# Hybrid attention block with window, forget-gated and memory heads, merged output

A Trainium2 kernel in raw Bass, and a series of changes to it. Each change is traced through the code, then its result is given.

The kernel runs separate engine programs whose order across engines comes only from hand-placed semaphores. SP loads weights into a ring of four `raw` slots, ACT writes their rounded high parts into `whi`, DVE writes the remainders into `wlo`, and PE multiplies both against split tokens, accumulating in PSUM. A group of heads takes `BODY_U` = 32 units, and ACT, DVE and PE walk these units in order, each running its own side steps inside them. In group 0 the side steps transpose and normalise `x`, turn the memory through DRAM, and compute the forget gate. One SBUF tensor, `group`, of 8192 columns is reused for `x`, memory, scratch, probabilities and results, so every reuse needs a semaphore between its old and new user.

## The inputs

The reference program's inputs, by name, type and shape:

~~~text
x: float32 [1, 256, 2048]
mem: float32 [1, 256, 2048]
norm_g: float32 [1, 2048]
mem_norm_g: float32 [1, 2048]
w_in: float32 [1, 2048, 18440]
b_forget: float32 [1, 8]
b_gate: float32 [1, 3, 2048]
rel_bias: float32 [32, 12]
q_norm_a: float32 [1, 128]
k_norm_a: float32 [1, 128]
q_norm_b: float32 [1, 128]
k_norm_b: float32 [1, 128]
q_norm_m: float32 [1, 256]
k_norm_m: float32 [1, 256]
w_mem_kv: float32 [1, 2048, 2048]
w_proj_a: float32 [1, 1536, 2048]
w_proj_b: float32 [1, 1024, 2048]
w_proj_m: float32 [1, 1024, 2048]
w_out: float32 [1, 2048, 2048]
~~~

## The kernel

This version passes the check below. Parts that the changes do not touch are left out, as marked.

~~~python
import math
import numpy as np
import concourse.bass as bass
from concourse import mybir
from concourse.alu_op_type import AluOpType as ALU
F32 = mybir.dt.float32
F32R = mybir.dt.float32r
ACT = mybir.ActivationFunctionType
AX = mybir.AxisListType
P = 128
D = 2048
S = 256
TT = S // P
KT = D // P
CW = 512
A_HEADS, B_HEADS, M_HEADS, HD, MD = 12, 8, 4, 128, 256
AW, BW, MW = A_HEADS * HD, B_HEADS * HD, M_HEADS * MD
B0 = 4 * AW
F0 = B0 + 4 * BW
M0 = F0 + B_HEADS
G0 = M0 + 2 * MW
EPS = 1e-6
MASKED = 1e30
LK = 4
X_COLS = (0, 256, 512, 1024, 1536, 2048)
U_X = (None, None, 1, 3, 5)
U_SUMX = ((4, 0, 1024), (6, 1024, 512), (7, 1536, 512)), ((3, 0, 1024), (5, 1024, 512), (7, 1536, 512))
UK = 2
RING = 4
CU = KT // UK
BODY_U = 4 * CU
PROJ_K = (MW // P, AW // P, BW // P)
MERGE_U = 3 * CU + sum(PROJ_K) // UK
M_GROUPS = MW // CW
A_GROUPS = AW // CW
B_GROUPS = BW // CW
AB_GROUPS = A_GROUPS + B_GROUPS
GROUPS = M_GROUPS + AB_GROUPS
LAST_M = M_GROUPS
NCH = D // CW
OZ_M, OZ_A, OZ_B = 0, PROJ_K[0], PROJ_K[0] + PROJ_K[1]
SEG = 3 * P
S_SCORES = 1
S_PV = 14
U_Z = (2, 3)
U_LOGITS = (3, 5)
U_PROBS = (4, 6)
U_OZ = (17, 18)
U_SQ = (10, 18)
U_NORM = (13, 21)
U_TURN = (15, 23)
U_SCALE = 22
U_BIAS = 28
U_CROW = (27, 28)
U_FORGET = (30, 31)
L_TURN = (11, 15)
U_PROBT = 9
U_PCOPY = 14
L_PROBT = 8
L_OZT = 13
L_MERGEDT = 6
U_OZT = 19
U_QSPLIT, U_KSPLIT, U_VSPLIT, U_PSPLIT = 24, 29, 30, 15
M_LATER = 3
U_SPLIT = (26, 27)
U_MERGEDT = 4
U_MERGED_SPLIT = (13, 14)
U_GAINS = 12
U_MEM_TURN = (8, 11, 14, 17)
U_MEM_SPLIT = (20, 21, 24, 25, 26, 27, 30, 31)
U_MEM_SQ = (11, 12)
U_LAST_MIX, U_LAST_TURN, L_LAST_TURN, U_LAST_SPLIT = (1, 2), 3, 5, (9, 10)
OUT_RUNS = ((0, 0, 12), (1, 0, 12), (0, 12, KT), (1, 12, KT), (2, 0, KT), (3, 0, KT))
OUT_UNITS = [(n, k) for n, k0, k1 in OUT_RUNS for k in range(k0, k1, UK)]
OUT_END = [max(s for s, (m, _) in enumerate(OUT_UNITS) if m == n) + 1 for n in range(D // CW)]
U_RESULT = ((15, 15), (18, 19), (26, 27))
U_STORE = (18, 21, 29)
U_V = (27, 28)
U_GATHER = (14, 17)
U_GATHER_LATER = ((8, 11), (13, 16))
def last_use(slot, n):
    return max(x for x in range(n) if x % RING == slot)
def fixed(n, value):
    return isinstance(n, int) and n == value
def hybrid_block(nc, x, mem, norm_g, mem_norm_g, w_in, b_forget, b_gate, rel_bias,
                 q_norm_a, k_norm_a, q_norm_b, k_norm_b, q_norm_m, k_norm_m,
                 w_mem_kv, w_proj_a, w_proj_b, w_proj_m, w_out, consts, onehot, out):
    def sb(name, shape, dt=F32):
        return nc.alloc_sbuf_tensor(name, shape, dt)
# ... lines 90 to 95 left out
    group = sb("group", [P, 8 * 1024])
    def part(at, n):
        return group[:, at:at + n]
    qT = part(0, 1024).rearrange("p (t b s) -> p t b s", t=TT, b=4)
    kT = part(1024, 1024).rearrange("p (i t b s) -> p t b i s", i=4, t=TT, b=4)
    v_sb = part(2048, 1024).rearrange("p (t c) -> p t c", t=TT)
    silz = part(3072, 1024).rearrange("p (t c) -> p t c", t=TT)
    qn = part(4096, 1024).rearrange("p (t c) -> p t c", t=TT)
    probs = part(5120, 4 * SEG).rearrange("p (h c) -> p h c", h=4)
    probs_m = part(5120, 1024).rearrange("p (h t c) -> p h t c", h=2, t=TT)
    bias = part(5120 + 4 * SEG, 4 * SEG).rearrange("p (h c) -> p h c", h=4)
    squares32 = part(5120 + 4 * SEG, 1024)
    prob_blocks = {"m": 4 * TT, "ab": 4 * 3}
    prob_flat = {k: part(5120, n * P) for k, n in prob_blocks.items()}
    prob_squares = {k: part(5120 + 4 * SEG, n * P) for k, n in prob_blocks.items()}
    prob_blocks["last"], prob_flat["last"], prob_squares["last"] = 4 * 3, prob_flat["ab"], part(0, 4 * SEG)
    oz_squares = part(5120, 1024)
    last_squares = part(2048, 1024)
    oz_landed = part(3 * 1024, 1024).rearrange("p (i t b s) -> p t b i s", i=4, t=TT, b=4)
    gx_rows = part(0, P)[0:KT]
    x_sb = part(2 * D, 2 * D).rearrange("p (t d) -> p t d", t=TT)
    split_q, split_k, split_v, split_p = ([o[:, at:at + 4].rearrange("p k s -> p (k s)") for o in ozT]
                                          for at in (12, 16, 20, 24))
    first_q, first_k = [q[:, 0:512] for q in split_q], split_k
    late_q = [m[:, 0:2].rearrange("p k s -> p (k s)") for m in mT]
    late_k = [m[:, 4:8].rearrange("p k s -> p (k s)") for m in mT]
    mem_sb = part(0, 2 * D).rearrange("p (t c) -> p t c", t=TT)
    mem_squares = part(5120, 1024)
    mem_landed = [part(at, 1024) for at in (2048, 3072, 5120, 3072)]
    waste = part(3 * D, D)
    fbT = part(6144, S)[0:2 * B_HEADS]
    cT = part(6144 + S, S)[0:B_HEADS]
    gates = [part(at, 1024).rearrange("p (t c) -> p t c", t=TT) for at in (4096, 1024, 2048)]
    merged, product = silz, qn
    gate_b = part(5120 + 4 * SEG, 3 * CW).rearrange("p (i c) -> p i c", i=3)
    res = [part(0, 1024), part(1024, 1024), part(5120, 1024), part(5120 + 4 * SEG, 1024)]
    res = [r.rearrange("p (t c) -> p t c", t=TT) for r in res]
    cst = sb("cst", [P, P + S + S])
    ident = cst[:, 0:P]
    tri = cst[:, P:P + S]
    causal = cst[:, P + S:P + 2 * S]
    oh = sb("oh", [33, SEG])
    rel = sb("rel", [33, A_HEADS])
    dvec = oh[0:A_HEADS, :]
# ... lines 140 to 149 left out
    half = sb("half", [P, 8])
    gx = sb("gx", [P, KT])
    gm = sb("gm", [P, KT])
    sqx = sb("sqx", [P, TT, 3])
    ssx = sb("ssx", [P, 4])
# ... lines 155 to 166 left out
    rel_dram = nc.dram_tensor("rel_by_distance", (A_HEADS, SEG), F32, kind="Internal").ap()
    crow_dram = nc.dram_tensor("forget_sums", (B_HEADS, S), F32, kind="Internal").ap()
    bias_dram = nc.dram_tensor("bias_tiles", (AB_GROUPS, P, 4, SEG), F32, kind="Internal").ap()
    turn_dram = [nc.dram_tensor(f"turned_{n}", (P, 4, 256), F32, kind="Internal").ap() for n in ("q", "k", "oz")]
    prob_dram = {k: nc.dram_tensor("turned_probs_" + k, (P, 4, n * 32), F32, kind="Internal").ap()
                 for k, n in prob_blocks.items()}
    means_dram = nc.dram_tensor("mem_means", (4, TT, 32), F32, kind="Internal").ap()
    mem_dram = [nc.dram_tensor(f"turned_mem_{c}", (P, 4, 256), F32, kind="Internal").ap() for c in range(4)]
    acc = [[nc.alloc_psum_tensor(f"acc{c}{t}", [P, CW], F32) for t in range(TT)] for c in range(2)]
    side = [nc.alloc_psum_tensor(f"side{i}", [P, CW], F32) for i in range(4)]
    x_banks = side + acc[1] + side[0:2]
    def x_bank(k):
        return (acc[1][0] if k == 1 else x_banks[k // 2])[:, k % 2 * S:k % 2 * S + S]
# ... lines 180 to 227 left out
    def x_cols(b):
        return slice(X_COLS[b], X_COLS[b + 1])
    block = nc.Block()
    with block as block:
        @block.sync
        def _(sp):
            sp.dma_start(ident, consts[:, 0:P]).then_inc(ident_in, 16)
            sp.dma_start(gx_rows, norm_g.rearrange("l (k p) -> (l k) p", p=P)).then_inc(g_in, 16)
            def load(view, col, k, slot):
                sp.dma_start(raw[:, slot], view[:, k:k + LK, bass.ds(col, CW)]).then_inc(load_in[slot], 16)
            def mem_half(i):
                cols = slice(i * D // 2, (i + 1) * D // 2)
                sp.dma_start(mem_sb[:, :, cols], mem_v[:, :, cols]).then_inc(mem_in[i], 16)
            def sp_x(b):
                sp.dma_start(x_sb[:, :, x_cols(b)], x_v[:, :, x_cols(b)]).then_inc(x_in[b], 16)
            def loads(chunks, u0, before, beside=None):
                i = 0
                for view, col, tiles in chunks:
                    for k in range(0, tiles, LK):
                        slot = i % RING
                        if i >= RING:
                            sp.wait_ge(lo_done, u0 + 2 * (i - RING) + 2)
                        elif before is not None:
                            sp.wait_ge(lo_done, u0 + 2 * (last_use(slot, before) - before) + 2)
                        if before is None and i == 0:
                            sp.dma_start(raw[:, 0, 1], view[:, 1, bass.ds(col, CW)]).then_inc(first_tile_in[1], 16)
                            sp_x(1)
                            sp.dma_start(raw[:, 0, UK:], view[:, UK:LK, bass.ds(col, CW)]).then_inc(load_in[0], 16)
                            sp_x(2)
                        elif before is None and i == 1:
                            sp.dma_start(raw[:, 1, 0:UK], view[:, k:k + UK, bass.ds(col, CW)])\
                              .then_inc(first_half_in, 16)
                            sp.dma_start(raw[:, 1, UK:], view[:, k + UK:k + LK, bass.ds(col, CW)])\
                              .then_inc(load_in[1], 16)
                            sp_x(3)
                        else:
                            load(view, col, k, slot)
                        if before is None and i == 2:
                            sp_x(4)
                        if before is None and i == 3:
                            sp.wait_ge(pre["gx"], 1)
                            mem_half(0)
                        if before is None and i == 5:
                            mem_half(1)
                            sp.dma_start(cst[:, P:], consts[:, P:]).then_inc(cst_in, 16)
                        if beside is not None:
                            beside(i)
                        i += 1
            def spread(dram, tile, signal):
                for i in range(4):
                    rows = slice(32 * i, 32 * i + 32)
                    sp.dma_start(dram[:, i].rearrange("(j p) n -> p j n", j=4),
                                 tile[rows].rearrange("p (j n) -> p j n", j=4)).then_inc(signal, 16)
            def gather(tile, dram, signal):
                sp.dma_start(tile, dram.rearrange("p i n -> p (i n)")).then_inc(signal, 16)
            def turn_write(norm, w):
                sp.wait_ge(turned, norm + 1)
                spread(turn_dram[w], squares32, turn_out)
            def turn_read(g, norm, w):
                sp.wait_ge(turn_out, 64 * norm + 64)
                if w and fixed(g, 0):
                    sp.wait_ge(pre["mem_turned"], 4)
                    sp.wait_ge(pre["summ"], TT)
# ... lines 291 to 293 left out
            def prob_turn(kind, a, i):
                if i == L_PROBT:
                    sp.wait_ge(prob_turned, a + 1)
                    spread(prob_dram[kind], prob_squares[kind], prob_out)
                if i == L_PROBT + 1:
                    sp.wait_ge(prob_out, 64 * a + 64)
                    gather(prob_squares[kind], prob_dram[kind], prob_in)
            def oz_turn(a, i):
                if i == L_OZT:
                    sp.wait_ge(oz_turned, a + 1)
                    spread(turn_dram[2], oz_squares, oz_out)
                if i == L_OZT + 1:
                    sp.wait_ge(oz_out, 64 * a + 64)
                    gather(part(3 * 1024, 1024), turn_dram[2], oz_in)
            def merged_turn(n, i):
                if i == L_MERGEDT:
                    sp.wait_ge(m_turned, n + 1)
                    spread(turn_dram[2], oz_squares, m_out)
                if i == L_MERGEDT + 1:
                    sp.wait_ge(m_out, 64 * n + 64)
                    gather(part(3 * 1024, 1024), turn_dram[2], m_in)
            def mem_write(c):
                sp.wait_ge(pre["mem_turned"], c + 1)
                spread(mem_dram[c], mem_squares, pre["mem_out"])
            def mem_read(c):
                sp.wait_ge(pre["mem_out"], 64 * (4 if c == 2 else c + 1))
                sp.wait_ge(pre["mem_turned"], 4 if c else 2)
                sp.wait_ge(pre["summ"], TT)
                if c == 3:
                    sp.wait_ge(pre["mT_lo"], 4)
                gather(mem_landed[c], mem_dram[c], pre[f"mem_back{c}"])
            def after_m(g):
                return isinstance(g, int) and 2 <= g <= LAST_M + 1
            def body(kind, g, b, u0, before):
                def beside(i):
                    if fixed(g, 0):
                        if i in (7, 8, 10):
                            mem_write((7, 8, 10).index(i))
                        if i == 10:
                            mem_read(0)
                    else:
                        prob_turn("m" if after_m(g) else "ab", g - 1, i)
                    if i == L_TURN[0]:
                        turn_write(2 * g, 0)
                    if i == L_TURN[0] + 1:
                        turn_read(g, 2 * g, 0)
                    if fixed(g, 0):
                        if i == 12:
                            mem_write(3)
                            mem_read(1)
                        if i == 13:
                            mem_read(2)
                    if i == L_TURN[1]:
                        turn_write(2 * g + 1, 1)
                        turn_read(g, 2 * g + 1, 1)
                        if fixed(g, 0):
                            mem_read(3)
                    if not fixed(g, 0):
                        oz_turn(g - 1, i)
                loads([(w, c, KT) for w, c in body_chunks(kind, b)], u0, before, beside)
            body("a", 0, 0, 0, None)
            for b in range(M_GROUPS):
# ... lines 356 to 359 left out
            with sp.Fori(A_GROUPS, AB_GROUPS) as b:
                body("b", b + M_GROUPS, b, ab0 + b * BODY_U, 2 * CU)
            def merge(n, first, u0, before):
                c = (n - first) * CW
                views = [(w_in_v[:, :, G0 + i * D:], KT) for i in (2, 0, 1)]
                views += [(w_pm, PROJ_K[0]), (w_pa, PROJ_K[1]), (w_pb, PROJ_K[2])]
                def beside(i):
                    if fixed(n, 0):
                        prob_turn("last", GROUPS - 1, i)
                        oz_turn(GROUPS - 1, i)
                    else:
                        merged_turn(n - 1, i)
# ... lines 372 to 422 left out
        def _(act):
            def hi(u0, s, lc, before=BODY_U):
                ld = s // 2
                slot = ld % RING
# ... lines 427 to 439 left out
                elif not fixed(u0, 0):
                    act.wait_ge(unit_used, u0 + last_use(s, before) - before + 1)
                act.activation(whi[:, s % RING], raw[:, slot, UK * (s % 2):UK * (s % 2) + UK], ACT.Copy)\
                   .then_inc(hi_done, 1)
# ... lines 444 to 448 left out
            def token_hi(k):
                act.wait_ge(pre["gx"], 1)
                act.wait_ge(pre["xT"], k // 2 + 1)
                act.activation(hT[0][:, k], x_bank(k), ACT.Copy, scale=gx[:, k:k + 1]).then_inc(pre["x_hi"], 1)
            def gather_bias(g, piece):
                c0, n, d0 = ((0, 2 * P, 0), (P, P, 2 * P))[piece]
                src = bass.AP(rel_dram.tensor, g * 4 * SEG + P - 1 + c0, [[SEG, 4], [-1, P], [1, n]])
                act.dma_start(bias_dram[g, :, :, d0:d0 + n].rearrange("p h c -> h p c"), src).then_inc(bias_out, 16)
            def beside_first(s):
                for i, (u, c0, n) in enumerate(U_SUMX[0]):
                    if s == u:
                        act.wait_ge(pre["xT"], (c0 + n) // 256)
                        xr = x_sb[:, 0, c0:c0 + n]
                        act.activation(xr, xr, ACT.Square, accum_out=sqx[:, 0, i:i + 1]).then_inc(pre["sumx0"], 1)
                if s in U_MEM_SQ:
                    t = U_MEM_SQ.index(s)
                    act.wait_ge(*(pre["summ"], t) if t else (pre["sumx1"], 3))
                    for i in range(2):
                        act.wait_ge(mem_in[i], 16)
                    act.activation(waste, mem_sb[:, t], ACT.Square, accum_out=ssx[:, 2 + t:3 + t])\
                       .then_inc(pre["summ"], 1)
                if s == 4:
                    with nc.allow_non_contiguous_dma(reason="eight columns, once"):
                        act.dma_start(wf[:], w_in_v[:, :, F0:F0 + B_HEADS]).then_inc(wf_in, 16)
                if s in U_MEM_SPLIT:
                    n = U_MEM_SPLIT.index(s)
                    c = n // 2
                    act.wait_ge(pre["gm"], 1)
                    act.wait_ge(pre[f"mem_back{c}"], 16)
                    landed = mem_landed[c].rearrange("p (i b u) -> p b i u", i=4, b=4)
                    for b in (n % 2 * 2, n % 2 * 2 + 1):
                        k = 4 * c + b
                        o = act.activation(mT[0][:, k].rearrange("p (i u) -> p i u", i=4), landed[:, b], ACT.Copy,
                                           scale=gm[:, k:k + 1])
                    o.then_inc(pre["mT_hi"], 1)
                if s == 12:
                    act.wait_ge(wf_in, 16)
                    act.activation(wf_hi, wf[:], ACT.Copy).then_inc(pre["wf_hi"], 1)
                if s == 20:
                    act.wait_ge(pre["vneg"], 1)
                    act.activation(ls[3][:], ls[2][:], ACT.Exp).then_inc(pre["e"], 1)
                if s == 11:
                    act.wait_ge(pre["dvec"], 1)
                    act.activation(dvec, side[2][0:A_HEADS, 0:SEG], ACT.Copy).then_inc(pre["dvec_sb"], 1)
                    act.wait_ge(pre["dvec_sb"], 1)
                    act.dma_start(rel_dram, dvec).then_inc(pre["dvec_out"], 16)
                if s == 22:
                    act.wait_ge(pre["u"], 1)
                    act.activation(ls[5][:], ls[4][:], ACT.Ln).then_inc(pre["ln"], 1)
                if s in U_GATHER:
                    if s == U_GATHER[0]:
                        act.wait_ge(pre["dvec_out"], 16)
                    gather_bias(0, U_GATHER.index(s))
                if s == 28:
                    act.wait_ge(pre["crow_sb"], 1)
                    act.dma_start(crow_dram, cT).then_inc(pre["crow_out"], 16)
            def beside_second(s):
                if s in U_CROW:
                    i = U_CROW.index(s)
                    act.wait_ge(*((turn_out, 64 * 4) if i else (oz_out, 64)))
                    act.wait_ge(pre["crow_out"], 16)
                    rows = crow_dram[4 * i:4 * i + 4].rearrange("(o h) c -> o h c", o=1)
                    act.dma_start((probs, bias)[i][:, :, 0:S], rows.to_broadcast([P, 4, S]))\
                       .then_inc(pre[f"crow_in{i}"], 16)
                if s == U_FORGET[1]:
                    keep_forget(0)
            def keep_forget(i):
                act.wait_ge(pre["fbias"], 2 * i + 2)
                act.dma_start(bias_dram[A_GROUPS + i], (probs, bias)[i]).then_inc(forget_out, 16)
            def square(kind, w, c, norm, t):
# ... lines 519 to 523 left out
                else:
                    act.wait_ge(turned, norm)
                r = t + (TT if kind == "m" and w else 0)
                act.activation(qn[:, t], acc[w][t][:], ACT.Square, scale=rsx[:, r:r + 1]).then_inc(squares, 1)
            def z_post(g, t):
# ... lines 529 to 569 left out
            def split_oz(k0, a, t):
                act.wait_ge(oz_in, 16 * a + 16)
                act.wait_ge(pre["fb"], 1)
                dst = ozT[0][:, bass.ds(k0, 4), t * P:(t + 1) * P].rearrange("p b (i s) -> p b i s", i=4)
                act.activation(dst, oz_landed[:, t], ACT.Copy).then_inc(oz_hi, 1)
# ... lines 575 to 606 left out
            def body(kind, g, b, lc, attn):
                u0 = g * BODY_U
                for s in range(BODY_U):
                    if attn is None and 0 < s < CU:
                        for k in (2 * s, 2 * s + 1):
                            token_hi(k)
                    hi(u0, s, lc)
                    if attn is None:
                        beside_first(s)
                    else:
                        if s in U_Z:
                            z_post(attn[1], U_Z.index(s))
                        attention(*attn, s)
                    if fixed(g, 2) and s == 0:
                        keep_forget(1)
                    if fixed(g, 1):
                        beside_second(s)
                        for i in range(1, A_GROUPS):
                            if s in U_GATHER_LATER[i - 1]:
                                gather_bias(i, U_GATHER_LATER[i - 1].index(s))
                    for w in range(2):
                        for t in range(TT):
                            if s == U_SQ[w] + t:
                                square(kind, w, 4 * g + w, 2 * g + w, t)
                    if s == U_SCALE:
                        scale_q(kind, g)
                    if kind == "m":
                        split_qkv(g, s)
                    else:
                        split_late(g, s)
                    if kind == "ab" and s == U_BIAS:
                        act.wait_ge(turn_out, 64 * (2 * g + 2))
                        if fixed(b, 0):
                            act.wait_ge(bias_out, 16 * 2)
                        else:
                            act.wait_ge(logits_done, 2 * g)
                        if fixed(b, 1):
                            act.wait_ge(bias_out, 16 * 2 * A_GROUPS)
                        act.dma_start(bias, bias_dram[bass.ds(b, 1)].rearrange("g p h c -> (g p) h c"))\
                           .then_inc(bias_in, 16)
            per = 2 * CU // RING
            body("ab", 0, 0, [0] * 4, None)
            body("m", 1, 0, [per] * 4, ("ab", 0, OZ_A))
            body("m", 2, 1, [2 * per] * 4, ("m", 1, OZ_M))
            body("ab", 3, 1, [3 * per] * 4, ("m", 2, OZ_M + 4))
            with act.Fori(2, AB_GROUPS) as b:
                body("ab", b + M_GROUPS, b, [(b + M_GROUPS) * per] * 4,
                     ("ab", b + M_GROUPS - 1, OZ_A + 4 * (b - 1)))
            m0 = GROUPS * BODY_U
            base = [GROUPS * per] * 4
            merge_l = [len(range(s, MERGE_U // 2, RING)) for s in range(RING)]
            def merged_split(n, t):
                act.wait_ge(m_in, 16 * n + 16)
                act.wait_ge(unit_used, (LAST_M + 1) * BODY_U)
                dst = mT[0][:, bass.ds(4 * n, 4), t * P:(t + 1) * P].rearrange("p b (i s) -> p b i s", i=4)
                act.activation(dst, oz_landed[:, t], ACT.Copy).then_inc(m_hi, 1)
            def merge(n, attn):
                lc = [base[s] + n * merge_l[s] for s in range(RING)]
                for s in range(MERGE_U):
                    hi(m0 + n * MERGE_U, s, lc, BODY_U if attn else MERGE_U)
                    if attn:
                        if s in U_Z:
                            z_post(attn[1], U_Z.index(s))
                        attention(*attn, s)
                    elif s in U_MERGED_SPLIT:
# ... lines 672 to 710 left out
        def _(dve):
            def lo(u0, s):
                if fixed(u0, 0) and s == 0:
                    for j in range(UK):
                        token_lo(j)
                        dve.wait_ge(*((hi_done, 1) if j else (pre["w_hi"], 1)))
                        dve.tensor_tensor(wlo[:, 0, j], raw[:, 0, j], whi[:, 0, j].bitcast(F32), ALU.subtract)\
                           .then_inc(lo_done if j else pre["w_lo"], 1)
                    return
                dve.wait_ge(hi_done, u0 + s + 1)
                dve.tensor_tensor(wlo[:, s % RING], raw[:, (s // 2) % RING, UK * (s % 2):UK * (s % 2) + UK],
                                  whi[:, s % RING].bitcast(F32), ALU.subtract).then_inc(lo_done, 1)
            def chain(name, n, ins):
                ins.then_inc(pre[name], 1)
                dve.wait_ge(pre[name], n)
            def token_squares(i, c0, n):
                dve.wait_ge(pre["xT"], (c0 + n) // 256)
                xr = x_sb[:, 1, c0:c0 + n]
                dve.tensor_tensor_reduce(out=xr, in0=xr, in1=xr, scale=1.0, scalar=0.0, op0=ALU.mult,
                                         op1=ALU.add, accum_out=sqx[:, 1, i:i + 1]).then_inc(pre["sumx1"], 1)
            def token_lo(k):
                dve.wait_ge(pre["gx"], 1)
                dve.wait_ge(pre["x_hi"], k + 1 if k < 2 else k // 2 * 2 + 2)
                dve.scalar_tensor_tensor(hT[1][:, k], x_bank(k), gx[:, k:k + 1], hT[0][:, k].bitcast(F32),
                                         ALU.mult, ALU.subtract).then_inc(pre["x_lo"], 1)
# ... lines 736 to 765 left out
            def silu(g, t):
                dve.wait_ge(z_tanh, 2 * g + t + 1)
                dve.scalar_tensor_tensor(silz[:, t], silz[:, t], 1.0, acc[1][t][:], ALU.add, ALU.mult)\
                   .then_inc(chunk_taken, 1)
            def logits(kind, a, step):
# ... lines 771 to 775 left out
                if fixed(a, 0):
                    dve.wait_ge(bias_in, 16)
                    dve.wait_ge(pre["mT_hi"], 8)
                    dve.wait_ge(pre["crow_out"], 16)
                else:
                    dve.wait_ge(bias_in, 16 * (a - M_GROUPS) + 16)
# ... lines 782 to 835 left out
            def split_oz(k0, a, t):
                dve.wait_ge(oz_hi, 2 * a + t + 1)
                hi, lo = (o[:, bass.ds(k0, 4), t * P:(t + 1) * P].rearrange("p b (i s) -> p b i s", i=4) for o in ozT)
                dve.tensor_tensor(lo, oz_landed[:, t], hi.bitcast(F32), ALU.subtract).then_inc(oz_lo, 1)
# ... lines 840 to 858 left out
            def low(pair, src):
                return dve.tensor_tensor(pair[1], src, pair[0].bitcast(F32), ALU.subtract)
            def split_late(g, s):
                if s == U_QSPLIT:
                    dve.wait_ge(mq_hi, g + 1)
                    low(first_q if fixed(g, 0) else late_q, part(512, 512)).then_inc(mq_lo, 1)
                if s == U_KSPLIT:
                    dve.wait_ge(mk_hi, g + 1)
                    low(first_k if fixed(g, 0) else late_k, part(1024, 1024)).then_inc(mk_lo, 1)
            def split_qkv(g, s):
                if s == U_QSPLIT:
                    dve.wait_ge(mq_hi, g + 1)
                    low(split_q, part(0, 1024)).then_inc(mq_lo, 1)
                if s == U_KSPLIT:
                    dve.wait_ge(mk_hi, g + 1)
                    low(split_k, part(1024, 1024)).then_inc(mk_lo, 1)
                if s == U_VSPLIT:
                    dve.wait_ge(mv_hi, g)
                    low(split_v, part(2048, 1024)).then_inc(mv_lo, 1)
# ... lines 878 to 883 left out
                o.then_inc(pre["fbias"], 1)
                dve.wait_ge(pre["fbias"], 2 * i + 1)
                for h in range(4):
                    hh = 4 * i + h
                    o = dve.scalar_tensor_tensor(tile[:, h, 0:2 * P], tile[:, h, 0:2 * P], ccol[:, 1, hh:hh + 1],
                                                 causal[:, 0:2 * P], ALU.subtract, ALU.add)
                o.then_inc(pre["fbias"], 1)
            def mem_turn(c):
                dve.wait_ge(mem_in[c // 2], 16)
                if c:
                    dve.wait_ge(pre["mem_out"], 64 * c)
                cols = slice(c * 512, (c + 1) * 512)
                for t in range(TT):
                    o = dve.transpose(mem_squares.rearrange("p (j b t s) -> p t b j s", j=4, b=4, t=TT)[:, t],
                                      mem_sb[:, t, cols].rearrange("p (b j s) -> p b j s", b=4, j=4))
                o.then_inc(pre["mem_turned"], 1)
            def beside_first(s):
                for i, (u, c0, n) in enumerate(U_SUMX[1]):
                    if s == u:
                        token_squares(i, c0, n)
                if s == 8:
                    dve.wait_ge(pre["sumx0"], 3)
                    dve.wait_ge(pre["sumx1"], 3)
                    dve.reduce_sum(ssx[:, 0:2], sqx[:], AX.X).then_inc(pre["sumx"], 1)
                    dve.wait_ge(pre["sumx"], 1)
                    dve.tensor_scalar(msx[:, 0:2], ssx[:, 0:2], 1.0 / D, EPS, ALU.mult, ALU.add)\
                       .then_inc(pre["meanx"], 1)
                if s == U_GAINS:
                    dve.wait_ge(pre["dvec"], 1)
                    dve.tensor_copy(gains[:], side[2][:, SEG:SEG + 8])
                    dve.tensor_copy(gm[:], side[2][:, SEG + 8:SEG + 8 + KT]).then_inc(pre["gm"], 1)
                    dve.wait_ge(pre["gm"], 1)
                    for i in range(AB_GROUPS):
                        c = 0 if i < A_GROUPS else 2
# ... lines 918 to 933 left out
                if s in U_MEM_SPLIT:
                    n = U_MEM_SPLIT.index(s)
                    c = n // 2
                    dve.wait_ge(pre["mT_hi"], n + 1)
                    landed = mem_landed[c].rearrange("p (i b u) -> p b i u", i=4, b=4)
                    for b in (n % 2 * 2, n % 2 * 2 + 1):
                        k = 4 * c + b
                        hi, lo_ = (m[:, k].rearrange("p (i u) -> p i u", i=4) for m in mT)
                        o = dve.scalar_tensor_tensor(lo_, landed[:, b], gm[:, k:k + 1], hi.bitcast(F32),
                                                     ALU.mult, ALU.subtract)
                    o.then_inc(pre["mT_lo"], 1)
# ... lines 945 to 952 left out
                        o = dve.scalar_tensor_tensor(ls[1][:, t], both[:, t, 1], rsx[:, t:t + 1], bf[:],
                                                     ALU.mult, ALU.add)
                    chain("vb", 1, o)
                    for t in range(TT):
                        o = dve.scalar_tensor_tensor(ls[0][:, t], both[:, t, 0], rsx[:, t:t + 1], ls[1][:, t],
                                                     ALU.mult, ALU.add)
                    chain("v0", 1, o)
                    chain("v1", 1, dve.tensor_scalar(ls[1][:], ls[0][:], -1.0, None, ALU.mult))
                    dve.tensor_tensor(ls[2][:], ls[0][:], ls[1][:], ALU.min).then_inc(pre["vneg"], 1)
                if s == 21:
                    dve.wait_ge(pre["e"], 1)
                    dve.tensor_scalar(ls[4][:], ls[3][:], 1.0, None, ALU.add).then_inc(pre["u"], 1)
                if s == 23:
                    dve.wait_ge(pre["ln"], 1)
                    chain("log1p", 1, dve.tensor_scalar(ls[1][:], ls[4][:], -1.0, None, ALU.add))
                    chain("log1p", 2, dve.tensor_tensor(ls[2][:], ls[3][:], ls[1][:], ALU.subtract))
                    chain("log1p", 3, dve.reciprocal(ls[6][:], ls[4][:]))
                    chain("log1p", 4, dve.tensor_tensor(ls[1][:], ls[2][:], ls[6][:], ALU.mult))
                    chain("log1p", 5, dve.tensor_tensor(ls[2][:], ls[1][:], ls[5][:], ALU.add))
                    chain("log1p", 6, dve.tensor_scalar(ls[6][:], ls[0][:], 0.0, None, ALU.min))
                    chain("log1p", 7, dve.tensor_tensor(ls[7][:], ls[6][:], ls[2][:], ALU.subtract))
                    dve.tensor_copy(ls[3][:], ls[7][:]).then_inc(pre["lf"], 1)
                if s == 26:
                    dve.wait_ge(pre["ccol"], 1)
                    dve.tensor_copy(ccol[:].rearrange("p t h -> p (t h)"), side[0][:, 0:TT * B_HEADS])\
                       .then_inc(pre["ccol_sb"], 1)
                    dve.tensor_copy(cT, side[1][0:B_HEADS, 0:S]).then_inc(pre["crow_sb"], 1)
            def beside_second(s):
                if s in U_FORGET:
                    i = U_FORGET.index(s)
                    dve.wait_ge(pre[f"crow_in{i}"], 16)
                    dve.wait_ge(pre["ccol_sb"], 1)
                    dve.wait_ge(cst_in, 16)
                    forget_bias(i)
            def body(kind, g, attn, b=None):
                u0 = g * BODY_U
                for s in range(BODY_U):
                    if attn is None and 0 < s < CU:
                        for k in (2 * s, 2 * s + 1):
                            token_lo(k)
                    lo(u0, s)
                    if s == (U_GAINS + 1 if fixed(g, 0) else 9) and kind == "ab":
                        if not fixed(g, 0):
                            dve.wait_ge(q_scaled, g)
                        dve.wait_ge(pre["gains"], 1)
                        dve.tensor_copy(gcur[:], gq[:, bass.ds(b, 1)]).then_inc(gains_set, 1)
                    if attn is None:
                        beside_first(s)
                    else:
                        for t in range(TT):
                            if s == U_Z[t] + 1:
                                silu(attn[1], t)
                        attention(*attn, s)
                    if fixed(g, 1):
                        beside_second(s)
                    for w in range(2):
                        if s == U_SQ[w] + 1:
                            norm_sums(g, 2 * g + w, kind)
                        for t in range(TT):
                            if s == U_NORM[w] + t:
                                normalise(kind, 2 * g + w, w, t)
                        if s == U_TURN[w]:
                            turn(g, 2 * g + w, w)
                    if kind == "m":
                        split_qkv(g, s)
                    else:
                        split_late(g, s)
                    if s in U_V:
                        t = U_V.index(s)
                        dve.wait_ge(unit_used, u0 + 3 * CU)
                        if attn is not None:
                            dve.wait_ge(pv_done, 2 * g)
                        else:
                            dve.wait_ge(pre["mT_hi"], 2)
                        r = t + (TT if kind == "m" else 0)
                        dve.tensor_scalar(v_sb[:, t], acc[0][t][:], rsx[:, r:r + 1], None, ALU.mult)\
                           .then_inc(chunk_taken, 1)
            dve.wait_ge(pre["gxT"], 1)
            dve.tensor_copy(gx[:], acc[0][1][:, 0:KT]).then_inc(pre["gx"], 1)
            body("ab", 0, None, 0)
            body("m", 1, ("ab", 0, OZ_A))
# ... lines 1034 to 1052 left out
            def merged_split(n, t):
                dve.wait_ge(m_hi, 2 * n + t + 1)
                hi, lo = (o[:, bass.ds(4 * n, 4), t * P:(t + 1) * P].rearrange("p b (i s) -> p b i s", i=4) for o in mT)
                dve.tensor_tensor(lo, oz_landed[:, t], hi.bitcast(F32), ALU.subtract).then_inc(m_lo, 1)
# ... lines 1057 to 1128 left out
        def _(pe):
# ... lines 1130 to 1146 left out
            def chunk_free(c):
                pe.wait_ge(chunk_taken, 2 * c - 2)
# ... lines 1149 to 1200 left out
            def attention(kind, a, k0, s):
# ... lines 1202 to 1204 left out
                if s == S_PV + (M_LATER if kind == "m" else 0):
                    pv(kind, a, 0)
                    pv(kind, a, 1)
            def tokens_T(b):
                pe.wait_ge(x_in[b], 16)
                for j in range(X_COLS[b] // 256, X_COLS[b + 1] // 256):
                    if j >= 6:
                        pe.wait_ge(pre["x_lo"], 2 * (j - 5))
                    for i in range(2):
                        for t in range(TT):
                            k = 2 * j + i
                            o = pe.transpose(x_bank(k)[:, t * P:t * P + P], x_sb[:, t, k * P:(k + 1) * P], ident)
                    o.then_inc(pre["xT"], 1)
            def keep_clock(n):
                for _ in range(n):
                    pe.transpose(acc[0][0][:, 0:P], ident, ident)
            pe.wait_ge(ident_in, 16)
            keep_clock(4)
            pe.wait_ge(g_in, 16)
            pe.transpose(acc[0][1][:, 0:KT], gx_rows, ident[0:KT, 0:KT]).then_inc(pre["gxT"], 1)
            tokens_T(0)
            keep_clock(9)
            tokens_T(1)
            keep_clock(2)
            def beside_first(s):
                if s in U_X:
                    tokens_T(U_X.index(s))
                if s == 15:
                    pe.wait_ge(pre["x_lo"], KT)
                    pe.wait_ge(pre["wf_lo"], 1)
                    for k in range(KT):
                        pe.matmul(side[0][0:2 * B_HEADS, 0:S], wf_both[:, k], hT[0][:, k], start=k == 0, stop=False,
                                  skip_group_check=True)
                        o = pe.matmul(side[0][0:B_HEADS, 0:S], wf_hi[:, k], hT[1][:, k], start=False,
                                      stop=k == KT - 1, skip_group_check=True)
                    o.then_inc(pre["fbT"], 1)
                if s == 9:
                    pe.wait_ge(pre["x_lo"], KT)
                    pe.wait_ge(rel_in, 16 * 2)
                    pe.wait_ge(vec_in, 16 * 7)
                    pe.wait_ge(pre["rel"], 1)
                    pe.transpose(side[2][:, SEG:SEG + 8 + KT], vec_rows[:], ident[0:8 + KT, 0:8 + KT])
                    pe.matmul(side[2][0:A_HEADS, 0:SEG], rel[:], oh[:], start=True, stop=True)\
                      .then_inc(pre["dvec"], 1)
                if s == 18:
                    pe.wait_ge(pre["fbT_sb"], 1)
                    for t in range(TT):
                        o = pe.transpose(side[1][:, 2 * t * B_HEADS:2 * (t + 1) * B_HEADS],
                                         fbT[:, t * P:(t + 1) * P], ident[0:2 * B_HEADS, 0:2 * B_HEADS])
                    o.then_inc(pre["fb"], 1)
                    pe.wait_ge(pre["dvec_sb"], 1)
                if s == 25:
                    pe.wait_ge(cst_in, 16)
                    pe.wait_ge(pre["lf"], 1)
                    pe.matmul(side[0][:, 0:B_HEADS], tri[:, 0:P], ls[7][:, 0], start=True, stop=True)
                    pe.matmul(side[0][:, B_HEADS:2 * B_HEADS], tri[:, P:S], ls[7][:, 0], start=True, stop=False)
                    pe.matmul(side[0][:, B_HEADS:2 * B_HEADS], tri[:, 0:P], ls[7][:, 1], start=False, stop=True)
                    pe.matmul(side[1][0:B_HEADS, 0:S], ls[7][:, 0], tri, start=True, stop=False)
                    pe.matmul(side[1][0:B_HEADS, P:S], ls[7][:, 1], tri[:, 0:P], start=False, stop=True)\
                      .then_inc(pre["ccol"], 1)
            def body(kind, g, attn):
                u0 = g * BODY_U
                for s in range(BODY_U):
                    w = s // CU
                    if attn is None:
                        beside_first(s)
                    else:
                        attention(*attn, s)
                    if s % CU == 0 and (attn is not None or w >= 2):
                        chunk_free(4 * g + w)
                    x_pair = hT
                    if kind == "m" and w in (1, 2):
                        x_pair = mT
                        if fixed(g, 1) and s == CU:
                            pe.wait_ge(pre["mT_lo"], 8)
                    unit(u0, s, x_pair, UK * (s % CU), acc[w % 2], s % CU == 0, s % CU == CU - 1)
# ... lines 1281 to 1318 left out
_INS = ["x", "mem", "norm_g", "mem_norm_g", "w_in", "b_forget", "b_gate", "rel_bias", "q_norm_a", "k_norm_a",
# ... lines 1320 to 1337 left out
def kernel(**inputs):
# ... lines 1339 to 1346 left out
    for name, value in named:
        a = _np.ascontiguousarray(value)
        arrays[f"in_{name}_dram"] = a
        args.append(nc.dram_tensor(f"in_{name}_dram", a.shape, _mybir.dt.from_np(a.dtype), kind="ExternalInput").ap())
    out = nc.dram_tensor("out_dram", (1, S, D), F32, kind="ExternalOutput").ap()
# ... lines 1352 to 1355 left out
~~~

## The check

Each version is built for the chip and then run in the instruction-level simulator with its race detector on. The run must end, and the outputs must be finite and agree with the reference within bounds. A version can fail by a data race (a PSUM bank conflict among them), a semaphore race, a deadlock, NaN or inf, wrong values, a read of memory that it has not written, or a refusal by the build. The simulator fills memory that was never written with NaN and refuses most reads of bytes that still belong to an earlier tile.

## Change 1, to the kernel above

~~~diff
--- before.py
+++ after.py
@@ -23,7 +23,7 @@
 MASKED = 1e30
 LK = 4
 X_COLS = (0, 256, 512, 1024, 1536, 2048)
-U_X = (None, None, 1, 3, 5)
+U_X = (None, None, 1, 3, 3)
 U_SUMX = ((4, 0, 1024), (6, 1024, 512), (7, 1536, 512)), ((3, 0, 1024), (5, 1024, 512), (7, 1536, 512))
 UK = 2
 RING = 4
@@ -60,7 +60,7 @@
 L_OZT = 13
 L_MERGEDT = 6
 U_OZT = 19
-U_QSPLIT, U_KSPLIT, U_VSPLIT, U_PSPLIT = 24, 29, 30, 15
+U_QSPLIT, U_KSPLIT, U_VSPLIT, U_PSPLIT = 24, 31, 30, 15
 M_LATER = 3
 U_SPLIT = (26, 27)
 U_MERGEDT = 4
@@ -120,7 +120,7 @@
     late_q = [m[:, 0:2].rearrange("p k s -> p (k s)") for m in mT]
     late_k = [m[:, 4:8].rearrange("p k s -> p (k s)") for m in mT]
     mem_sb = part(0, 2 * D).rearrange("p (t c) -> p t c", t=TT)
-    mem_squares = part(5120, 1024)
+    mem_squares = [part(at, 1024) for at in (5120, 5120 + 4 * SEG, 5120, 5120)]
     mem_landed = [part(at, 1024) for at in (2048, 3072, 5120, 3072)]
     waste = part(3 * D, D)
     fbT = part(6144, S)[0:2 * B_HEADS]
@@ -260,10 +260,9 @@
                             sp.dma_start(raw[:, 1, UK:], view[:, k + UK:k + LK, bass.ds(col, CW)])\
                               .then_inc(load_in[1], 16)
                             sp_x(3)
+                            sp_x(4)
                         else:
                             load(view, col, k, slot)
-                        if before is None and i == 2:
-                            sp_x(4)
                         if before is None and i == 3:
                             sp.wait_ge(pre["gx"], 1)
                             mem_half(0)
@@ -314,7 +313,7 @@
                     gather(part(3 * 1024, 1024), turn_dram[2], m_in)
             def mem_write(c):
                 sp.wait_ge(pre["mem_turned"], c + 1)
-                spread(mem_dram[c], mem_squares, pre["mem_out"])
+                spread(mem_dram[c], mem_squares[c], pre["mem_out"])
             def mem_read(c):
                 sp.wait_ge(pre["mem_out"], 64 * (4 if c == 2 else c + 1))
                 sp.wait_ge(pre["mem_turned"], 4 if c else 2)
@@ -890,11 +889,11 @@
                 o.then_inc(pre["fbias"], 1)
             def mem_turn(c):
                 dve.wait_ge(mem_in[c // 2], 16)
-                if c:
+                if c > 1:
                     dve.wait_ge(pre["mem_out"], 64 * c)
                 cols = slice(c * 512, (c + 1) * 512)
                 for t in range(TT):
-                    o = dve.transpose(mem_squares.rearrange("p (j b t s) -> p t b j s", j=4, b=4, t=TT)[:, t],
+                    o = dve.transpose(mem_squares[c].rearrange("p (j b t s) -> p t b j s", j=4, b=4, t=TT)[:, t],
                                       mem_sb[:, t, cols].rearrange("p (b j s) -> p b j s", b=4, j=4))
                 o.then_inc(pre["mem_turned"], 1)
             def beside_first(s):
@@ -1227,8 +1226,9 @@
             tokens_T(1)
             keep_clock(2)
             def beside_first(s):
-                if s in U_X:
-                    tokens_T(U_X.index(s))
+                for b, u in enumerate(U_X):
+                    if s == u:
+                        tokens_T(b)
                 if s == 15:
                     pe.wait_ge(pre["x_lo"], KT)
                     pe.wait_ge(pre["wf_lo"], 1)
~~~

The change loads and transposes the last piece of `x` earlier, moves `U_KSPLIT` to 31, gives `mem_squares` a separate region for its second chunk, and drops that chunk's `mem_out` wait. Two things are to be checked: whether `mem_squares[1]` and ACT's writes to the overlapping `waste` are ordered, and whether `mem_read(0)` starts only after every transfer into `mem_dram[0]` has landed.

`waste = part(3 * D, D)` covers columns 6144 to 8191 of `group`, and `mem_squares[1]` covers 6656 to 7679. ACT writes `waste` in units 11 and 12 (`U_MEM_SQ`); `U_MEM_TURN` gives chunk 1 to DVE in unit 11. Under `if c > 1:`, `mem_turn(1)` waits only for `mem_in[0]`. DVE's `lo(0, 11)` has awaited `hi_done` 12, which ACT raises in `hi`, ahead of that unit's Square. The Square waits for `sumx1` and `mem_in`, not for `mem_turned`. The two writes to the shared columns have no order, so turned memory can be lost.

Each `spread` adds 4 × 16 = 64 to `mem_out`, and writes 0 and 1 can now be in flight together, so 64 alone could mix their arrivals (the Trainium skill, "DMA: Bandwidth & Descriptors"). SP, however, runs `mem_write(2)` before `mem_read(0)`, and its `mem_turned` 3 follows DVE's wait for `mem_out` 128, the full sum of two writes. `mem_dram[0]` has landed. The race on `group` stands.

Verdict: it fails with a data race.

Result: the version failed with a data race.

~~~text
RaceCondition: Single-core race (core 0)
WRITE(group) without proper synchronization with prior op WRITE(group) which is Activation instruction #38, but this WRITE is only synchronized with Activation instructions through #37.
Prior Instruction I-983 : ACT Activation wait:S[mem_in1]>=16 out=[dt.float32@group_set+6144:[[8192, 128], [1, 2048]], dt.float32@ssx_set+2:[[4, 128], [1, 1]]] in=[dt.float32@group_set:[[8192, 128], [1, 2048]], 0, 1, 0] func=ActivationFunctionType.Square  update:S[pre_summ]++1
Current Instruction I-2529 : DVE StreamTranspose wait:S[mem_in0]>=16 out=[dt.float32@group_set+6656:[[8192, 128], [64, 4], [256, 4], [1, 32]]] in=[dt.float32@group_set+512:[[8192, 128], [1, 512]]] 
~~~

## Change 2, to the kernel above

~~~diff
--- before.py
+++ after.py
@@ -23,7 +23,7 @@
 MASKED = 1e30
 LK = 4
 X_COLS = (0, 256, 512, 1024, 1536, 2048)
-U_X = (None, None, 1, 3, 5)
+U_X = (None, None, 1, 3, 3)
 U_SUMX = ((4, 0, 1024), (6, 1024, 512), (7, 1536, 512)), ((3, 0, 1024), (5, 1024, 512), (7, 1536, 512))
 UK = 2
 RING = 4
@@ -260,10 +260,9 @@
                             sp.dma_start(raw[:, 1, UK:], view[:, k + UK:k + LK, bass.ds(col, CW)])\
                               .then_inc(load_in[1], 16)
                             sp_x(3)
+                            sp_x(4)
                         else:
                             load(view, col, k, slot)
-                        if before is None and i == 2:
-                            sp_x(4)
                         if before is None and i == 3:
                             sp.wait_ge(pre["gx"], 1)
                             mem_half(0)
@@ -473,7 +472,7 @@
                 if s in U_MEM_SPLIT:
                     n = U_MEM_SPLIT.index(s)
                     c = n // 2
-                    act.wait_ge(pre["gm"], 1)
+                    act.wait_ge(pre["gx"], 1)
                     act.wait_ge(pre[f"mem_back{c}"], 16)
                     landed = mem_landed[c].rearrange("p (i b u) -> p b i u", i=4, b=4)
                     for b in (n % 2 * 2, n % 2 * 2 + 1):
@@ -481,10 +480,10 @@
                         o = act.activation(mT[0][:, k].rearrange("p (i u) -> p i u", i=4), landed[:, b], ACT.Copy,
                                            scale=gm[:, k:k + 1])
                     o.then_inc(pre["mT_hi"], 1)
-                if s == 12:
+                if s == 9:
                     act.wait_ge(wf_in, 16)
                     act.activation(wf_hi, wf[:], ACT.Copy).then_inc(pre["wf_hi"], 1)
-                if s == 20:
+                if s == 17:
                     act.wait_ge(pre["vneg"], 1)
                     act.activation(ls[3][:], ls[2][:], ACT.Exp).then_inc(pre["e"], 1)
                 if s == 11:
@@ -492,7 +491,7 @@
                     act.activation(dvec, side[2][0:A_HEADS, 0:SEG], ACT.Copy).then_inc(pre["dvec_sb"], 1)
                     act.wait_ge(pre["dvec_sb"], 1)
                     act.dma_start(rel_dram, dvec).then_inc(pre["dvec_out"], 16)
-                if s == 22:
+                if s == 19:
                     act.wait_ge(pre["u"], 1)
                     act.activation(ls[5][:], ls[4][:], ACT.Ln).then_inc(pre["ln"], 1)
                 if s in U_GATHER:
@@ -1227,8 +1226,9 @@
             tokens_T(1)
             keep_clock(2)
             def beside_first(s):
-                if s in U_X:
-                    tokens_T(U_X.index(s))
+                for b, u in enumerate(U_X):
+                    if s == u:
+                        tokens_T(b)
                 if s == 15:
                     pe.wait_ge(pre["x_lo"], KT)
                     pe.wait_ge(pre["wf_lo"], 1)
~~~

The change brings the last piece of `x` forward, makes ACT's memory split wait on `gx` instead of `gm`, and moves ACT's `wf_hi`, Exp and Ln steps three units earlier. Two things are to be checked: whether the write of `gm` is ordered before ACT's reads of it, and whether DVE can signal `vneg` and `u` without later `hi` units from ACT.

DVE copies `gm` in unit `U_GAINS` = 12 and waits there for `pre["gm"]` itself. ACT's first memory split, at unit 20, waits for `mem_back0`. SP issues that gather after `mem_write(2)`, which awaits `mem_turned` 3, and DVE raises 3 in its third turn, at unit 14 by `U_MEM_TURN`. The copy is therefore ordered before every ACT read of `gm`, even with `gx` in the changed line.

ACT's unit 17 runs `hi`, bringing `hi_done` to 18, and then stops at `act.wait_ge(pre["vneg"], 1)`. The `vneg` chain needs the forget logits, which PE transposes under its `if s == 18:`. DVE's unit 18 opens with `lo(0, 18)`, which waits for `hi_done` 19, and that `hi` is behind ACT's wait. Only a chain completed before DVE's unit 18 could escape, and the moved Ln closes that way too: at unit 19 ACT has issued 20 `hi` steps and waits for `u`, raised under DVE's `if s == 21:` after a `lo` needing `hi_done` 22. ACT and DVE wait on each other.

Verdict: it deadlocks.

Result: the version deadlocked.

~~~text
DeadlockException: Deadlock detected!
simulate(): machine quiescent with 44 timeline(s) still parked — deadlock:
  core 0 I-1018: parked on SemWait { wait: SyncWait { sync_type: semaphore, id: 215, ant_name: Some("pre_vneg"), wait_mode: sem_ge_imm, wait_value: Some(1), wait_reg: None }, receive_overhead_ns: 8 }
  core 0 I-1019: parked on DeviceAcquire { device: Engine { engine: Activation, component: WAIT_STAGE }, role: OTHER, parts: DeviceParts { mask: 65535, mode: 0 } }
  core 0 I-122: parked on SemWait { wait: SyncWait { sync_type: semaphore, id: 122, ant_name: Some("lo_done"), wait_mode: sem_ge_imm, wait_value: Some(20), wait_reg: None }, receive_overhead_ns: 0 }
[cut]
~~~

## Change 3, to the kernel above

~~~diff
--- before.py
+++ after.py
@@ -23,7 +23,7 @@
 MASKED = 1e30
 LK = 4
 X_COLS = (0, 256, 512, 1024, 1536, 2048)
-U_X = (None, None, 1, 3, 5)
+U_X = (None, None, 1, 3, 3)
 U_SUMX = ((4, 0, 1024), (6, 1024, 512), (7, 1536, 512)), ((3, 0, 1024), (5, 1024, 512), (7, 1536, 512))
 UK = 2
 RING = 4
@@ -60,7 +60,7 @@
 L_OZT = 13
 L_MERGEDT = 6
 U_OZT = 19
-U_QSPLIT, U_KSPLIT, U_VSPLIT, U_PSPLIT = 24, 29, 30, 15
+U_QSPLIT, U_KSPLIT, U_VSPLIT, U_PSPLIT = 24, 31, 30, 15
 M_LATER = 3
 U_SPLIT = (26, 27)
 U_MERGEDT = 4
@@ -120,7 +120,7 @@
     late_q = [m[:, 0:2].rearrange("p k s -> p (k s)") for m in mT]
     late_k = [m[:, 4:8].rearrange("p k s -> p (k s)") for m in mT]
     mem_sb = part(0, 2 * D).rearrange("p (t c) -> p t c", t=TT)
-    mem_squares = part(5120, 1024)
+    mem_squares = [part(at, 1024) for at in (5120, 5120 + 4 * SEG, 5120, 5120)]
     mem_landed = [part(at, 1024) for at in (2048, 3072, 5120, 3072)]
     waste = part(3 * D, D)
     fbT = part(6144, S)[0:2 * B_HEADS]
@@ -260,10 +260,9 @@
                             sp.dma_start(raw[:, 1, UK:], view[:, k + UK:k + LK, bass.ds(col, CW)])\
                               .then_inc(load_in[1], 16)
                             sp_x(3)
+                            sp_x(4)
                         else:
                             load(view, col, k, slot)
-                        if before is None and i == 2:
-                            sp_x(4)
                         if before is None and i == 3:
                             sp.wait_ge(pre["gx"], 1)
                             mem_half(0)
@@ -314,7 +313,7 @@
                     gather(part(3 * 1024, 1024), turn_dram[2], m_in)
             def mem_write(c):
                 sp.wait_ge(pre["mem_turned"], c + 1)
-                spread(mem_dram[c], mem_squares, pre["mem_out"])
+                spread(mem_dram[c], mem_squares[c], pre["mem_out"])
             def mem_read(c):
                 sp.wait_ge(pre["mem_out"], 64 * (4 if c == 2 else c + 1))
                 sp.wait_ge(pre["mem_turned"], 4 if c else 2)
@@ -327,8 +326,6 @@
             def body(kind, g, b, u0, before):
                 def beside(i):
                     if fixed(g, 0):
-                        if i in (7, 8, 10):
-                            mem_write((7, 8, 10).index(i))
                         if i == 10:
                             mem_read(0)
                     else:
@@ -890,11 +887,11 @@
                 o.then_inc(pre["fbias"], 1)
             def mem_turn(c):
                 dve.wait_ge(mem_in[c // 2], 16)
-                if c:
+                if c > 1:
                     dve.wait_ge(pre["mem_out"], 64 * c)
                 cols = slice(c * 512, (c + 1) * 512)
                 for t in range(TT):
-                    o = dve.transpose(mem_squares.rearrange("p (j b t s) -> p t b j s", j=4, b=4, t=TT)[:, t],
+                    o = dve.transpose(mem_squares[c].rearrange("p (j b t s) -> p t b j s", j=4, b=4, t=TT)[:, t],
                                       mem_sb[:, t, cols].rearrange("p (b j s) -> p b j s", b=4, j=4))
                 o.then_inc(pre["mem_turned"], 1)
             def beside_first(s):
@@ -1227,8 +1224,9 @@
             tokens_T(1)
             keep_clock(2)
             def beside_first(s):
-                if s in U_X:
-                    tokens_T(U_X.index(s))
+                for b, u in enumerate(U_X):
+                    if s == u:
+                        tokens_T(b)
                 if s == 15:
                     pe.wait_ge(pre["x_lo"], KT)
                     pe.wait_ge(pre["wf_lo"], 1)
~~~

The change brings the last piece of `x` forward, moves `U_KSPLIT` to 31, gives the second memory chunk its own `mem_squares` region, and removes the `mem_write` calls at loads 7, 8 and 10. Two things are to be checked: whether `mem_out` still reaches every count that `mem_turn` and `mem_read` await, and whether `mem_squares[1]` is ordered against `waste`.

`mem_turn(2)` waits for `mem_out` 128 and `mem_read(0)` waits for 64, while one `spread` adds 4 × 16 = 64. With the calls at loads 7, 8 and 10 gone, only `mem_write(3)` at load 12 is left. It stands behind `mem_read(0)` at load 10 and itself needs `mem_turned` 4. `mem_out` therefore stays at 0, which would stop SP at load 10 and DVE at its third turn, unit 14.

`mem_squares[1]` covers columns 6656 to 7679 of `group`, and `waste` covers 6144 to 8191. DVE turns chunk 1 in unit 11 (`U_MEM_TURN`), and `if c > 1:` leaves `mem_in[0]` as that turn's only wait. `lo(0, 11)` has awaited `hi_done` 12, which ACT raises before unit 11's Square into `waste`; the Square waits only for `sumx1` and `mem_in`. The two writes are unordered, a data race. It is met before the stall: unit 11 precedes unit 14, and SP passes into load 10 only once `lo_done` reaches 2 * (10 - 4) + 2 = 14.

Verdict: it fails with a data race.

Result: the version failed with a data race.

~~~text
RaceCondition: Single-core race (core 0)
WRITE(group) without proper synchronization with prior op WRITE(group) which is Activation instruction #38, but this WRITE is only synchronized with Activation instructions through #37.
Prior Instruction I-968 : ACT Activation wait:S[mem_in1]>=16 out=[dt.float32@group_set+6144:[[8192, 128], [1, 2048]], dt.float32@ssx_set+2:[[4, 128], [1, 1]]] in=[dt.float32@group_set:[[8192, 128], [1, 2048]], 0, 1, 0] func=ActivationFunctionType.Square  update:S[pre_summ]++1
Current Instruction I-2514 : DVE StreamTranspose wait:S[mem_in0]>=16 out=[dt.float32@group_set+6656:[[8192, 128], [64, 4], [256, 4], [1, 32]]] in=[dt.float32@group_set+512:[[8192, 128], [1, 512]]] 
~~~

## Change 4, to the kernel above

~~~diff
--- before.py
+++ after.py
@@ -23,7 +23,7 @@
 MASKED = 1e30
 LK = 4
 X_COLS = (0, 256, 512, 1024, 1536, 2048)
-U_X = (None, None, 1, 3, 5)
+U_X = (None, None, 1, 3, 3)
 U_SUMX = ((4, 0, 1024), (6, 1024, 512), (7, 1536, 512)), ((3, 0, 1024), (5, 1024, 512), (7, 1536, 512))
 UK = 2
 RING = 4
@@ -260,10 +260,9 @@
                             sp.dma_start(raw[:, 1, UK:], view[:, k + UK:k + LK, bass.ds(col, CW)])\
                               .then_inc(load_in[1], 16)
                             sp_x(3)
+                            sp_x(4)
                         else:
                             load(view, col, k, slot)
-                        if before is None and i == 2:
-                            sp_x(4)
                         if before is None and i == 3:
                             sp.wait_ge(pre["gx"], 1)
                             mem_half(0)
@@ -1227,8 +1226,9 @@
             tokens_T(1)
             keep_clock(2)
             def beside_first(s):
-                if s in U_X:
-                    tokens_T(U_X.index(s))
+                for b, u in enumerate(U_X):
+                    if s == u:
+                        tokens_T(b)
                 if s == 15:
                     pe.wait_ge(pre["x_lo"], KT)
                     pe.wait_ge(pre["wf_lo"], 1)
~~~

The change issues the last `x` load right after the fourth and has PE transpose both pieces at unit 3, with a loop replacing the `U_X.index` lookup. Two things are to be checked: whether each `x_bank` that `tokens_T(4)` overwrites has already been read by `token_hi` and `token_lo`, and whether its `x_lo` waits can be met while PE stands before unit 3.

`tokens_T(4)` covers j = 6 and 7, so k = 12 to 15. `x_banks[6]` and `x_banks[7]` are `side[0]` and `side[1]`, which held k = 0 and k = 2, 3; k = 1 went to `acc[1][0]`. PE waits for `x_lo` 2 before j = 6 and for `x_lo` 4 before j = 7. `token_lo` raises `x_lo` once per k, in order, after awaiting the `x_hi` that `token_hi` raises with its own read. Both readers are done with each bank, which is the per-bank guard that the Trainium skill's page "PSUM — Partial Sum Buffer" asks for.

`x_lo` 4 comes from `token_lo(2)` and `token_lo(3)` in DVE's unit 1. They need `token_hi(2)` and `token_hi(3)` in ACT's unit 1, which need `xT` 2, raised by `tokens_T(0)` and `tokens_T(1)` before PE's units begin. Nothing there needs PE's unit 3. SP issues `sp_x(4)` at load 1 with no semaphore wait before it, and the loop calls `tokens_T(3)` then `tokens_T(4)`, so `xT` still counts to 8 in column order.

Verdict: it passes the check.

Result: the version passed the check.

## Change 5, to the kernel above

~~~diff
--- before.py
+++ after.py
@@ -492,14 +492,14 @@
                     act.activation(dvec, side[2][0:A_HEADS, 0:SEG], ACT.Copy).then_inc(pre["dvec_sb"], 1)
                     act.wait_ge(pre["dvec_sb"], 1)
                     act.dma_start(rel_dram, dvec).then_inc(pre["dvec_out"], 16)
-                if s == 22:
+                if s == 19:
                     act.wait_ge(pre["u"], 1)
                     act.activation(ls[5][:], ls[4][:], ACT.Ln).then_inc(pre["ln"], 1)
                 if s in U_GATHER:
                     if s == U_GATHER[0]:
                         act.wait_ge(pre["dvec_out"], 16)
                     gather_bias(0, U_GATHER.index(s))
-                if s == 28:
+                if s == 25:
                     act.wait_ge(pre["crow_sb"], 1)
                     act.dma_start(crow_dram, cT).then_inc(pre["crow_out"], 16)
             def beside_second(s):
@@ -637,6 +637,7 @@
                     if kind == "ab" and s == U_BIAS:
                         act.wait_ge(turn_out, 64 * (2 * g + 2))
                         if fixed(b, 0):
+                            act.wait_ge(pre["crow_out"], 16)
                             act.wait_ge(bias_out, 16 * 2)
                         else:
                             act.wait_ge(logits_done, 2 * g)
~~~

The change moves ACT's Ln step from unit 22 to 19 and its `crow_dram` store from unit 28 to 25, and adds a `crow_out` wait before the first `bias` load. Two things are to be checked: whether DVE can signal `u` while ACT waits at unit 19, and whether DVE can signal `crow_sb` while ACT waits at unit 25.

DVE raises `u` under `if s == 21:` in `beside_first`, which `body` calls after `lo(u0, s)`; `lo(0, 21)` waits for `hi_done` 22. ACT also runs `hi` before `beside_first`, so at unit 19 it has issued 20 `hi` steps when it meets `act.wait_ge(pre["u"], 1)`. ACT's queue is strict FIFO (the Trainium skill, "PSUM — Partial Sum Buffer"), so the `hi` steps of units 20 and 21 stay behind the wait. So does the Square for w = 1, t = 1, due at `U_SQ[1] + t` = 19 after `beside_first`; it is the fourth `squares` increment, and DVE calls `norm_sums` for that pair in its own unit 19. DVE cannot reach unit 21, so `u` never comes and neither engine moves.

`crow_sb` is raised under DVE's `if s == 26:`, after `lo(0, 26)` has awaited `hi_done` 27. At unit 25 ACT would have issued 26. That is a second circle of the same kind, but ACT meets unit 19 first, and the added `crow_out` wait at `U_BIAS` = 28 lies behind both.

Verdict: it deadlocks.

Result: the version deadlocked.

~~~text
DeadlockException: Deadlock detected!
simulate(): machine quiescent with 54 timeline(s) still parked — deadlock:
  core 0 I-1028: parked on SemWait { wait: SyncWait { sync_type: semaphore, id: 217, ant_name: Some("pre_u"), wait_mode: sem_ge_imm, wait_value: Some(1), wait_reg: None }, receive_overhead_ns: 8 }
  core 0 I-1030: parked on DeviceAcquire { device: Engine { engine: Activation, component: WAIT_STAGE }, role: OTHER, parts: DeviceParts { mask: 65535, mode: 0 } }
  core 0 I-128: parked on SemWait { wait: SyncWait { sync_type: semaphore, id: 122, ant_name: Some("lo_done"), wait_mode: sem_ge_imm, wait_value: Some(22), wait_reg: None }, receive_overhead_ns: 0 }
[cut]
~~~

## Change 6, on top of change 4

~~~diff
--- before.py
+++ after.py
@@ -958,10 +958,10 @@
                     chain("v0", 1, o)
                     chain("v1", 1, dve.tensor_scalar(ls[1][:], ls[0][:], -1.0, None, ALU.mult))
                     dve.tensor_tensor(ls[2][:], ls[0][:], ls[1][:], ALU.min).then_inc(pre["vneg"], 1)
-                if s == 21:
+                if s == 18:
                     dve.wait_ge(pre["e"], 1)
                     dve.tensor_scalar(ls[4][:], ls[3][:], 1.0, None, ALU.add).then_inc(pre["u"], 1)
-                if s == 23:
+                if s == 20:
                     dve.wait_ge(pre["ln"], 1)
                     chain("log1p", 1, dve.tensor_scalar(ls[1][:], ls[4][:], -1.0, None, ALU.add))
                     chain("log1p", 2, dve.tensor_tensor(ls[2][:], ls[3][:], ls[1][:], ALU.subtract))
@@ -971,7 +971,7 @@
                     chain("log1p", 6, dve.tensor_scalar(ls[6][:], ls[0][:], 0.0, None, ALU.min))
                     chain("log1p", 7, dve.tensor_tensor(ls[7][:], ls[6][:], ls[2][:], ALU.subtract))
                     dve.tensor_copy(ls[3][:], ls[7][:]).then_inc(pre["lf"], 1)
-                if s == 26:
+                if s == 23:
                     dve.wait_ge(pre["ccol"], 1)
                     dve.tensor_copy(ccol[:].rearrange("p t h -> p (t h)"), side[0][:, 0:TT * B_HEADS])\
                        .then_inc(pre["ccol_sb"], 1)
@@ -990,7 +990,7 @@
                         for k in (2 * s, 2 * s + 1):
                             token_lo(k)
                     lo(u0, s)
-                    if s == (U_GAINS + 1 if fixed(g, 0) else 9) and kind == "ab":
+                    if s == 9 and kind == "ab":
                         if not fixed(g, 0):
                             dve.wait_ge(q_scaled, g)
                         dve.wait_ge(pre["gains"], 1)
~~~

The change moves three DVE steps of the forget-gate chain three units earlier, to units 18, 20 and 23, and copies the first group's `gcur` at unit 9. Two things are to be checked: whether `gains` is signalled before DVE waits for it at unit 9, and whether `e`, `ln` and `ccol` can each arrive without work that DVE issues after the corresponding wait.

`dve.tensor_copy(gains[:], side[2][:, SEG:SEG + 8])` stands under `if s == U_GAINS:`, with `U_GAINS` = 12, and the loop over `AB_GROUPS` follows in that branch. The edited condition makes DVE run `dve.wait_ge(pre["gains"], 1)` for group 0 in unit 9, after `lo(0, 9)` and before `beside_first(9)`. The awaited gains are thus made by the same engine, three units further down its own in-order queue. PE can raise `dvec` at its unit 9, but the DVE branch that uses it is also behind the wait. `lo_done` stays at 10, PE lacks the low weights of unit 10, and ACT's four `whi` slots run out before unit 14. Every engine stops.

ACT raises `e` at unit 20 and `ln` at 22. PE raises `ccol` under `if s == 25:`, after unit 24, whose low weights come from `lo(0, 24)`; DVE's wait for `ccol` at unit 23 precedes that `lo`. This is another circle, but DVE never passes unit 9 to reach units 18, 20 or 23.

Verdict: it deadlocks.

Result: the version deadlocked.

~~~text
DeadlockException: Deadlock detected!
simulate(): machine quiescent with 46 timeline(s) still parked — deadlock:
  core 0 I-1005: parked on SemWait { wait: SyncWait { sync_type: semaphore, id: 123, ant_name: Some("unit_used"), wait_mode: sem_ge_imm, wait_value: Some(11), wait_reg: None }, receive_overhead_ns: 8 }
  core 0 I-1007: parked on DeviceAcquire { device: Engine { engine: Activation, component: WAIT_STAGE }, role: OTHER, parts: DeviceParts { mask: 65535, mode: 0 } }
  core 0 I-2525: parked on SemWait { wait: SyncWait { sync_type: semaphore, id: 176, ant_name: Some("pre_gains"), wait_mode: sem_ge_imm, wait_value: Some(1), wait_reg: None }, receive_overhead_ns: 7 }
  core 0 I-2527: parked on DeviceAcquire { device: Engine { engine: DVE, component: WAIT_STAGE }, role: OTHER, parts: DeviceParts { mask: 65535, mode: 0 } }
[cut]
~~~
